# A change to a kernel

A Trainium2 kernel in Tile for eight cores. Each change is traced through the code before it is run; then its result is given, and at the end why.

## The inputs

From the reference program:

~~~python
D_MODEL = 2048
BATCH = 1
SEQ = 256
DEPTH = 1
CTX_LEN = 256
GRID_W = 64
HEAD_DIM = 64
N_Q_HEADS = D_MODEL // (2 * HEAD_DIM)
N_KV_HEADS = N_Q_HEADS // 4
ATTN_WIDTH = N_Q_HEADS * HEAD_DIM
KV_WIDTH = N_KV_HEADS * HEAD_DIM
POOL_WINDOWS = (2, 4, 8, 16)
POOL_GROUPS = len(POOL_WINDOWS)
POOL_WIDTH = D_MODEL - ATTN_WIDTH
POOL_GROUP_DIM = POOL_WIDTH // POOL_GROUPS
MIX_WIDTH = ATTN_WIDTH + POOL_WIDTH
IN_WIDTH = ATTN_WIDTH + 2 * KV_WIDTH + POOL_WIDTH
D_FF = 4 * D_MODEL
WINDOW = 128
BLOCK = 128
ROPE_BASE = 10000.0
N_MOD = 6
EPS = 1e-6
NEG_INF = -1e30
kernel_name = "hymba_style_window_gqa_pool_diffusion_block"
_drawn_inputs = setup_float32
def setup_float32(seed: int = 0) -> dict:
    key = jax.random.key(0)
    ks = jax.random.split(key, 18)
    f32 = jnp.float32
    nrm = lambda k, shape, s: jax.random.normal(k, shape, f32) * s
    return {
        "x": nrm(ks[0], (BATCH, SEQ, D_MODEL), 1.0),
        "c": nrm(ks[1], (BATCH, D_MODEL), 1.0),
        "ctx": nrm(ks[2], (BATCH, CTX_LEN, D_MODEL), 1.0),
        "c_ctx": nrm(ks[3], (D_MODEL,), 1.0),
        "norm_attn_w": 1.0 + nrm(ks[4], (DEPTH, D_MODEL), 0.02),
        "norm_mlp_w": 1.0 + nrm(ks[5], (DEPTH, D_MODEL), 0.02),
        "w_ada": nrm(ks[6], (DEPTH, D_MODEL, N_MOD * D_MODEL), 0.5 * D_MODEL ** -0.5),
        "b_ada": nrm(ks[7], (DEPTH, N_MOD * D_MODEL), 0.02),
        "w_in": nrm(ks[8], (DEPTH, D_MODEL, IN_WIDTH), D_MODEL ** -0.5),
        "attn_sink": nrm(ks[9], (DEPTH, N_Q_HEADS), 1.0),
        "pool_w": nrm(ks[10], (DEPTH, POOL_GROUPS, POOL_GROUP_DIM, POOL_GROUP_DIM), POOL_GROUP_DIM ** -0.5),
        "pool_scale": 1.0 + nrm(ks[11], (DEPTH, POOL_WIDTH), 0.1),
        "w_out": nrm(ks[12], (DEPTH, MIX_WIDTH, D_MODEL), MIX_WIDTH ** -0.5),
        "w_mlp_up": nrm(ks[13], (DEPTH, D_MODEL, D_FF), D_MODEL ** -0.5),
        "w_mlp_down": nrm(ks[14], (DEPTH, D_FF, D_MODEL), D_FF ** -0.5),
        "final_norm_w": 1.0 + nrm(ks[15], (D_MODEL,), 0.02),
    }
def setup_float32(seed=0):
    import zlib
    import numpy as np
    out = dict(_drawn_inputs(seed))
    spreads = {}
    factors = {'ctx': 3.62,
     'norm_attn_w': 8.0,
     'norm_mlp_w': 5.816,
     'attn_sink': 8.0,
     'pool_scale': 2.756,
     'final_norm_w': 2.762}
    for name, (base, spread) in spreads.items():
        noise = np.random.default_rng([zlib.crc32(name.encode()), seed]).standard_normal(out[name].shape)
        drawn = base * np.exp(spread * noise) if base else spread * noise
        out[name] = __import__('jax').numpy.asarray(drawn.astype(out[name].dtype))
    for name, factor in factors.items():
        out[name] = (out[name] * factor).astype(out[name].dtype)
    return out
def setup_inputs():
    return {k: jnp.asarray(v).astype(jnp.bfloat16) for k, v in setup_float32(0).items()}
~~~

## The kernel

This version passes the check below.

~~~python
import numpy as np
import ml_dtypes
import concourse.bass as bass
from concourse import mybir
BF = mybir.dt.bfloat16
H16 = mybir.dt.float16
F32 = mybir.dt.float32
ALU = mybir.AluOpType
ACTF = mybir.ActivationFunctionType
AX = mybir.AxisListType
ALL8 = ("core_a", "core_b", "hbm")
PAIR = ("core_a", "core_b")
EPS = 1e-6
def input_shard_spec():
    return {
        "x": (None, None, ALL8),
        "ctx": (None, None, ALL8),
        "norm_attn_w": (None, ALL8),
        "norm_mlp_w": (None, ALL8),
        "w_in": (None, ALL8, None),
        "attn_sink": (None, ALL8),
        "pool_w": (None, PAIR, None, None),
        "pool_scale": (None, PAIR),
        "w_out": (None, None, ALL8),
        "w_mlp_up": (None, None, ALL8),
        "w_mlp_down": (None, ALL8, None),
    }
def _tables():
    bf = ml_dtypes.bfloat16
    ident = np.eye(128, dtype=np.float32)
    rot = np.zeros((128, 128), np.float32)
    for m in range(128):
        d = m % 32
        if d < 16:
            rot[m + 16, m] = -1.0
        else:
            rot[m - 16, m] = 1.0
    q = np.arange(128)
    mask0 = np.where(q[None, :] > q[:, None], -1e30, 0.0).astype(np.float32)
    mask1 = np.where(q[None, :] < q[:, None], -1e30, 0.0).astype(np.float32)
    tb = np.concatenate([ident, mask0, mask1], axis=1).astype(bf)
    t = np.arange(256)
    inv = 10000.0 ** (-np.arange(0, 32, 2, dtype=np.float32) / np.float32(32))
    inv = inv.astype(np.float32)
    ang = np.zeros((128, 256), np.float32)
    for p in range(128):
        d = p % 64
        pos = (t // 64) if d < 32 else (t % 64)
        ang[p] = pos.astype(np.float32) * inv[d % 16]
    dup = np.zeros((128, 128), np.float32)
    for m in range(128):
        dup[m % 64, m] = 1.0
    t16 = np.concatenate([ident, rot, dup, np.cos(ang), np.sin(ang)], axis=1).astype(np.float16)
    pm = np.zeros((8, 128, 256), np.float32)
    for r in range(8):
        g, h = r // 2, r % 2
        w = (2, 4, 8, 16)[g]
        lo = np.clip(t - w // 2, 0, 256)
        hi = np.clip(t - w // 2 + w, 0, 256)
        s = np.arange(256)[:, None]
        P = ((s >= lo[None]) & (s < hi[None])) / (hi - lo)[None].astype(np.float64)
        P = P - np.eye(256)
        pm[r, :, 0:128] = P[h * 128 : h * 128 + 128, h * 128 : h * 128 + 128]
        halo = P[120:136, h * 128 : h * 128 + 128].copy()
        tok = np.arange(120, 136)
        halo[(tok // 128) == h] = 0
        pm[r, :, 128:256] = np.tile(halo, (8, 1))
    tl = np.zeros((128, 392), np.float32)
    for p in range(128):
        tl[p, 7 + (p % 16) * 8] = 1.0
        tl[p, 136 + (p % 16) * 8 + p // 16] = 1.0
    for j in range(8):
        tl[j, 264 + j : 392 : 8] = 1.0
    ms = np.zeros((128, 128), np.float32)
    for k in range(128):
        ms[k, (k // 8) * 8 : (k // 8) * 8 + 8] = 1.0
    return tb, t16, pm.astype(np.float16), tl.astype(bf), ms
def kernel(tc, ins, outs):
    nc = tc.nc
    tb_np, t16_np, pm_np, tl_np, ms_np = _tables()
    tb_d = nc.inline_tensor(tb_np, name="t_tb")
    t16_d = nc.inline_tensor(t16_np, name="t_t16")
    pm_d = nc.inline_tensor(pm_np, name="t_pm")
    tl_d = nc.inline_tensor(tl_np, name="t_tl")
    ms_d = nc.inline_tensor(ms_np, name="t_ms")
    sync, act, dve, pe = nc.sync, nc.scalar, nc.vector, nc.tensor
    wada = ins["w_ada"][0].rearrange("(p k) (g c) -> p k g c", p=128, g=6)
    SH_A, SC_A, G_A, SH_M, SC_M, G_M = range(6)
    SYNC = mybir.DependencyInfo(mybir.DependencyClass.Sync, mybir.DependencyReason.DATA)
    loads = []
    def ld(out, in_, gate=None, depth=3):
        i = sync.dma_start(out=out, in_=in_)
        if depth and len(loads) >= depth:
            tc.add_manual_dep(i.ins, loads[-depth].ins.name, SYNC, reason="pace")
        if gate is not None:
            tc.add_manual_dep(i.ins, gate.ins.name, SYNC, reason="gate")
        loads.append(i)
        return i
    with tc.sbuf_pool(name="main", bufs=1) as mp, tc.psum_pool(name="ps", bufs=8) as pp, tc.manual_schedule():
        def ps(name, dt=F32):
            return pp.tile([128, 512 if dt == F32 else 1024], dt, tag="ps", name=name)
        tb = mp.tile([128, 384], BF, name="tb")
        t16 = mp.tile([128, 896], H16, name="t16")
        pm = mp.tile([128, 256], H16, name="pm")
        pw = mp.tile([128, 2, 256], BF, name="pw")
        cc_raw = mp.tile([128, 2, 16], BF, name="cc_raw")
        vrow = mp.tile([1, 2306], BF, name="vrow")
        ones = mp.tile([128, 128], BF, name="ones")
        ident = tb[:, 0:128]
        ident16, rotT, dup16 = t16[:, 0:128], t16[:, 128:256], t16[0:64, 256:384]
        cosT, sinT = t16[:, 384:640], t16[:, 640:896]
        wout = mp.tile([128, 16, 256], BF, name="wout")
        wup = [mp.tile([128, 16, 256], BF, name=f"wup{i}") for i in range(4)]
        aT = [mp.tile([128, 8, 128], BF, name=f"aT{h}") for h in range(2)]
        mT = mp.tile([128, 8, 2, 128], BF, name="mT")
        zall = [mp.tile([128, 8, 2, 128], BF, name="zall0"), mp.tile([128, 8, 2, 130], BF, name="zall1")]
        ssall = [mp.tile([8, 128], F32, name=f"ssall{h}") for h in range(2)]
        e0d = mp.tile([128, 8, 4], F32, name="e0d")
        x1r = mp.tile([128, 2, 256], BF, name="x1r")
        gmb = mp.tile([128, 8, 256], BF, name="gmb")
        r4 = [[mp.tile([128, 512], BF, name=f"r4_{h}_{n}") for n in range(4)] for h in range(2)]
        fin = [mp.tile([128, 8, 256], BF, name=f"fin{h}") for h in range(2)]
        xT = mp.tile([128, 2, 256], BF, name="xT")
        mod = mp.tile([128, 6, 2, 2], F32, name="mod")
        vcol = mp.tile([128, 8], F32, name="vcol")
        sC = mp.tile([128, 16, 2], BF, name="sC")
        early = tc.sbuf_pool(name="early", bufs=1)
        ep = early.__enter__()
        xc = ep.tile([128, 4, 256], BF, name="xc")
        win_kv = ep.tile([128, 2, 512], BF, name="win_kv")
        win_q = ep.tile([128, 2, 1024], BF, name="win_q")
        win_u = ep.tile([128, 2, 1024], BF, name="win_u")
        sk = ep.tile([64, 4, 2, 512], H16, name="sk")
        sq = ep.tile([128, 8, 256], H16, name="sq")
        sv = ep.tile([128, 4, 2, 4, 64], H16, name="sv")
        su = ep.tile([128, 4, 2, 256], H16, name="su")
        suh = ep.tile([16, 4, 2, 256], H16, name="suh")
        rk = ep.tile([64, 8, 512], H16, name="rk")
        rq = ep.tile([128, 8, 256], H16, name="rq")
        rv = ep.tile([128, 8, 256], H16, name="rv")
        ru = ep.tile([128, 8, 256], H16, name="ru")
        rb = ep.tile([128, 8, 5], F32, name="rb")
        ruh = ep.tile([128, 256], H16, name="ruh")
        ld(xc[:, 0:2, :], ins["x"][0].rearrange("(t p) f -> p t f", p=128), depth=0)
        pid = sync.partition_id()
        act.dma_start(out=xc[:, 2:4, :], in_=ins["ctx"][0].rearrange("(t p) f -> p t f", p=128))
        wt = mp.tile([128, 512], BF, name="wt")
        epst = mp.tile([128, 1], F32, name="epst")
        dve.memset(epst[:], EPS)
        dve.memset(wt[:], 0.0)
        dve.memset(ones[:], 1.0)
        onef = mp.tile([1, 1], F32, name="onef")
        dve.memset(onef[:], 1.0)
        dmy = mp.tile([128, 4], F32, name="dmy")
        act.activation(dmy[:, 3:4], epst[:], ACTF.Exp)
        act.dma_start(out=cc_raw[:, 0, :], in_=ins["c"][0].rearrange("(p k) -> p k", p=128))
        act.dma_start(out=cc_raw[:, 1, :], in_=ins["c_ctx"].rearrange("(p k) -> p k", p=128))
        act.dma_start(out=tb[:], in_=tb_d[:, :])
        winv = ins["w_in"][0].rearrange("(k p) c -> p k c", p=128)
        ada = {}
        def load_ada(kind, gate=None, depth=3, halves=(0, 1)):
            for hf in halves:
                t = mp.tile([128, 8, 256], BF, tag="ada", bufs=6, name=f"ada{kind}_{hf}")
                ld(t[:], wada[:, hf * 8 : hf * 8 + 8, kind, bass.ds(pid * 256, 256)], gate=gate, depth=depth)
                ada[kind, hf] = t
        def warm(n, name):
            pw_ = ps(f"warm_{name}")
            for _ in range(n):
                pe.matmul(pw_[:], lhsT=wt[:, 0:128], rhs=wt[:], start=True, stop=True)
        G = [list(range(8))]
        shared = [e0d, rk, rq, rv, ru, ruh, rb, mT, x1r, gmb] + aT + zall + ssall + r4[0] + r4[1] + fin
        coll = tc.collective(replica_groups=G, shared_outs=[t[:] for t in shared], sems=30)
        cl = coll.__enter__()
        semi = iter(cl.sems)
        def send(dst, src, pat, rep=True, **kw):
            s = next(semi)
            k = dict(repeat=pat) if rep else dict(rearrange=pat)
            inc = cl.remote_dma_broadcast_einops(dst, src, remote_sem=s, **k, **kw)
            cl.wait_inc(s, inc, acquire=[dst])
        ss = mp.tile([128, 4], F32, name="ss")
        junk = mp.tile([128, 256], BF, name="junk")
        junkd = mp.tile([128, 256], F32, name="junkd")
        ec = mp.tile([128, 32], F32, name="ec")
        for t in range(2):
            dve.scalar_tensor_tensor(junkd[:], xc[:, t, :], 1.0, xc[:, t, :], ALU.mult, ALU.mult, accum_out=ss[:, t : t + 1])
        for t in range(2, 4):
            ss_last = act.activation(junk[:], xc[:, t, :], ACTF.Square, accum_out=ss[:, t : t + 1])
        send(e0d[:], ss[:], "R p f -> S p R f")
        act.activation(ec[:], cc_raw[:].rearrange("p a k -> p (a k)"), ACTF.Exp, scale=-1.0)
        act.activation(dmy[:, 0:1], ec[:, 0:1], ACTF.Sqrt)
        ec1 = mp.tile([128, 32], F32, name="ec1")
        dve.tensor_scalar(ec1[:], ec[:], 1.0, None, ALU.add)
        dve.reciprocal(ec1[:], ec1[:])
        dve.tensor_tensor(
            sC[:].rearrange("p k a -> p a k"), cc_raw[:], ec1[:].rearrange("p (a k) -> p a k", a=2), ALU.mult
        )
        id16 = mp.tile([128, 128], H16, name="id16")
        dve.tensor_copy(id16[:], ident)
        load_ada(SC_A, depth=0)
        ld(vrow[0:1, 1536:1792], ins["norm_attn_w"][0:1, :], depth=0, gate=ss_last)
        ld(
            vrow[0:1, 0:1536].rearrange("o (g c) -> o g c", g=6),
            ins["b_ada"].rearrange("o (g c) -> o g c", g=6)[:, :, bass.ds(pid * 256, 256)],
            depth=0,
        )
        ld(win_kv[:], winv[:, :, 1024:1536], depth=0)
        ld(win_q[:], winv[:, :, 0:1024], depth=0)
        load_ada(SH_A, depth=0, halves=(0,))
        load_ada(SH_A, depth=0, halves=(1,))
        ld(vrow[0:1, 1792:2048], ins["norm_mlp_w"][0:1, :], depth=0)
        ld(vrow[0:1, 2048:2304], ins["pool_scale"][0:1, :], depth=0)
        ld(vrow[0:1, 2304:2306], ins["attn_sink"][0:1, :], depth=0)
        ld(win_u[:], winv[:, :, 1536:2560], depth=0)
        ld(t16[:], t16_d[:, :], depth=0)
        pv = ps("pv")
        def to_col(a, b):
            for i in range(a, min(b, 6)):
                pe.matmul(pv[:, i : i + 1], lhsT=vrow[0:1, 1536 + i * 128 : 1664 + i * 128], rhs=ones[0:1, 0:1], start=True, stop=True)
            if b == 8:
                pe.matmul(pv[:, 6:8], lhsT=ones[0:1, :], rhs=vrow[0:1, 2304:2306], start=True, stop=True)
            dve.tensor_copy(vcol[:, a : min(b, 6)], pv[:, a : min(b, 6)])
            if b == 8:
                dve.tensor_scalar(vcol[:, 6:8], pv[:, 6:8], -1.0, None, ALU.mult)
        pmods = {}
        def ada_mm(kind, hfs=(0, 1)):
            if 0 in hfs:
                pmods[kind] = [ps(f"pmod{kind}_{ft}") for ft in range(2)]
            for hf in hfs:
                for ft in range(2):
                    for k in range(8):
                        pe.matmul(pmods[kind][ft][:, 0:2], lhsT=ada[kind, hf][:, k, ft * 128 : ft * 128 + 128], rhs=sC[:, hf * 8 + k, 0:2], start=(hf == 0 and k == 0), stop=False)
                    if hf:
                        pe.matmul(pmods[kind][ft][:, 0:2], lhsT=vrow[0:1, kind * 256 + ft * 128 : kind * 256 + ft * 128 + 128], rhs=ones[0:1, 0:2], start=False, stop=True)
        def ada_row(kind, k0=0, k1=16):
            if k0 == 0:
                pmods[kind] = ps(f"pmod{kind}")
                pe.matmul(pmods[kind][0:1, 0:256], lhsT=ones[0:1, 0:1], rhs=vrow[0:1, kind * 256 : kind * 256 + 256], start=True, stop=False)
            for k in range(k0, k1):
                pe.matmul(pmods[kind][0:1, 0:256], lhsT=sC[:, k, 0:1], rhs=ada[kind, k // 8][:, k % 8, :], start=False, stop=(k == 15))
            if k1 == 16:
                row = mp.tile([1, 256], F32, tag="mrow", bufs=2, name=f"mrow{kind}")
                dve.tensor_copy(row[:], pmods[kind][0:1, 0:256])
                pmods[kind] = row
        def row_to_col(kind):
            row = pmods[kind]
            pc = ps(f"pcol{kind}")
            for ft in range(2):
                pe.matmul(pc[:, ft : ft + 1], lhsT=row[0:1, ft * 128 : ft * 128 + 128], rhs=onef[0:1, 0:1], start=True, stop=True)
            dve.tensor_copy(mod[:, kind, :, 0], pc[:, 0:2])
        warm(10, "a")
        ada_mm(SC_A, (0,))
        warm(3, "b")
        rs = mp.tile([128, 4], F32, name="rs")
        dve.tensor_reduce(rs[:], e0d[:].rearrange("p r t -> p t r"), AX.X, ALU.add)
        act.activation(rs[:], rs[:], ACTF.Sqrt, bias=epst[:], scale=1.0 / 2048)
        dve.reciprocal(rs[:], rs[:])
        xn = ep.tile([128, 4, 256], H16, name="xn")
        for t in range(4):
            if t % 2:
                act.activation(xn[:, t, :], xc[:, t, :], ACTF.Copy, scale=rs[:, t : t + 1])
            else:
                dve.tensor_scalar(xn[:, t, :], xc[:, t, :], rs[:, t : t + 1], None, ALU.mult)
        to_col(0, 2)
        ada_mm(SC_A, (1,))
        amul = mp.tile([128, 2, 2], F32, name="amul")
        for ft in range(2):
            dve.tensor_scalar(amul[:, ft, :], pmods[SC_A][ft][:, 0:2], 1.0, vcol[:, ft : ft + 1], ALU.add, ALU.mult)
        warm(0, "c")
        xnT = []
        for ft in range(2):
            pt = ps(f"pt{ft}", H16)
            for t in range(4):
                pe.transpose(pt[:, t * 128 : t * 128 + 128], xn[:, t, ft * 128 : ft * 128 + 128], id16[:])
            xnT.append(pt)
        warm(0, "d")
        hT = ep.tile([128, 2, 512], H16, name="hT")
        for c in range(2):
            for ft in range(2):
                sl = slice(c * 256, c * 256 + 256)
                if ft:
                    act.activation(hT[:, ft, sl], xnT[ft][:, sl], ACTF.Copy, scale=amul[:, ft, c : c + 1])
                else:
                    dve.tensor_scalar(hT[:, ft, sl], xnT[ft][:, sl], amul[:, ft, c : c + 1], None, ALU.mult)
        for gp in range(2):
            p = ps(f"pk{gp}")
            for kt in range(2):
                pe.matmul(p[:], lhsT=win_kv[:, kt, gp * 128 : gp * 128 + 128], rhs=hT[:, kt, :], start=(kt == 0), stop=(kt == 1))
            for x in range(2):
                (dve.tensor_copy if gp else act.copy)(sk[:, 2 * gp + x, 0, :], p[64 * x : 64 * x + 64, :])
        for gp in (0, 1):
            (dve if gp else nc.gpsimd).tensor_copy(sk[:, 2 * gp : 2 * gp + 2, 1, :], sk[:, 2 * gp : 2 * gp + 2, 0, :])
        send(rk[:], sk[:].rearrange("p g h f -> p (g h) f"), "R p S f -> S p R f", rep=False)
        for i in range(4):
            p = ps(f"pq{i}")
            for j in range(2):
                for kt in range(2):
                    d = i * 2 + j
                    pe.matmul(p[:, j * 256 : j * 256 + 256], lhsT=win_q[:, kt, d * 128 : d * 128 + 128], rhs=hT[:, kt, 0:256], start=(kt == 0), stop=(kt == 1))
            (dve.tensor_copy if i >= 2 else act.copy)(sq[:, 2 * i : 2 * i + 2, :].rearrange("p a b -> p (a b)"), p[:])
        send(rq[:], sq[:], "R p S f -> S p R f", rep=False)
        sb = ep.tile([128, 8, 5], F32, name="sb")
        dve.memset(sb[:], 0.0)
        sh16 = ep.tile([128, 2, 2], H16, name="sh16")
        ada_mm(SH_A)
        for ft in range(2):
            dve.tensor_copy(sh16[:, ft, :], pmods[SH_A][ft][:, 0:2])
        to_col(2, 8)
        pb = ps("pbias")
        for S in range(8):
            for kt in range(2):
                pe.matmul(pb[:, S : S + 1], lhsT=win_q[:, kt, S * 128 : S * 128 + 128], rhs=sh16[:, kt, 0:1], start=(kt == 0), stop=(kt == 1))
        for g in range(4):
            for kt in range(2):
                pe.matmul(pb[0:64, 8 + g * 2 : 10 + g * 2], lhsT=win_kv[:, kt, g * 64 : g * 64 + 64], rhs=sh16[:, kt, :], start=(kt == 0), stop=(kt == 1))
        for g in range(4):
            for kt in range(2):
                pe.matmul(pb[0:64, 16 + g * 2 : 18 + g * 2], lhsT=win_kv[:, kt, 256 + g * 64 : 320 + g * 64], rhs=sh16[:, kt, :], start=(kt == 0), stop=(kt == 1))
        dve.tensor_copy(sb[:, :, 0], pb[:, 0:8])
        for h in range(2):
            dve.tensor_copy(sb[0:64, h::2, 1:3], pb[0:64, 8:16].rearrange("p (g c) -> p g c", g=4))
            sb_last = dve.tensor_copy(sb[0:64, h::2, 3:5], pb[0:64, 16:24].rearrange("p (g c) -> p g c", g=4))
        send(rb[:], sb[:], "R p S f -> S p R f", rep=False)
        load_ada(G_A, depth=0, halves=(0,), gate=sb_last)
        for i in range(2):
            p = ps(f"pvv{i}")
            for j in range(2):
                tt = i * 2 + j
                for kt in range(2):
                    pe.matmul(p[:, j * 256 : j * 256 + 256], lhsT=hT[:, kt, tt * 128 : tt * 128 + 128], rhs=win_kv[:, kt, 256:512], start=(kt == 0), stop=(kt == 1))
            src = p[:].rearrange("p (t g d) -> p g t d", t=2, g=4)
            (dve.tensor_copy if i else act.copy)(sv[:, :, 0, 2 * i : 2 * i + 2, :], src)
        v_last = dve.tensor_copy(sv[:, :, 1, :, :], sv[:, :, 0, :, :])
        send(rv[:], sv[:].rearrange("p g h t d -> p (g h) (t d)"), "R p S f -> S p R f", rep=False)
        ld(pm[:], pm_d[bass.ds(pid, 1), :, :].rearrange("o p c -> (o p) c"), gate=v_last, depth=0)
        ld(pw[:], ins["pool_w"][0, 0].rearrange("(k p) d -> p k d", p=128), depth=0)
        load_ada(G_A, depth=0, halves=(1,))
        load_ada(SC_M, depth=0, halves=(0,))
        def u_proj(tt, engs):
            for n in range(2):
                p = ps(f"pu{tt}{n}")
                for kt in range(2):
                    pe.matmul(p[:], lhsT=hT[:, kt, tt * 128 : tt * 128 + 128], rhs=win_u[:, kt, n * 512 : n * 512 + 512], start=(kt == 0), stop=(kt == 1))
                i = (dve.tensor_copy if engs[n] else act.copy)(su[:, 2 * n : 2 * n + 2, tt, :], p[:].rearrange("p (g c) -> p g c", g=2))
            return i
        u_proj(0, (0, 1))
        upv = ins["w_mlp_up"][0].rearrange("(k p) c -> p k c", p=128)
        def load_up(i, hf, gate=None):
            ld(wup[i][:, hf * 8 : hf * 8 + 8, :], upv[:, hf * 8 : hf * 8 + 8, i * 256 : i * 256 + 256], gate=gate)
        kf = mp.tile([128, 512], H16, name="kf")
        qf = mp.tile([128, 256], H16, name="qf")
        rp = {}
        bsum = mp.tile([128, 5], F32, name="bsum")
        vb16 = mp.tile([64, 2], H16, name="vb16")
        dve.tensor_reduce(bsum[:], rb[:].rearrange("p r f -> p f r"), AX.X, ALU.add)
        dve.tensor_copy(bsum[64:128, 1:3], bsum[0:64, 1:3])
        dve.tensor_copy(vb16[:], bsum[0:64, 3:5])
        def rope_a(psum_sum, name):
            raw = mp.tile([128, 256], H16, name=f"raw_{name}")
            act.activation(raw[:], psum_sum[:, 0:256], ACTF.Identity, bias=bsum[:, 1:2] if name == "k" else bsum[:, 0:1])
            rp[name] = raw
        def rope_b(name, dst):
            raw = rp[name]
            t1 = mp.tile([128, 256], H16, name=f"t1_{name}")
            t2 = mp.tile([128, 256], H16, name=f"t2_{name}")
            dve.tensor_tensor(t1[:], raw[:], cosT, ALU.mult)
            pr = ps(f"prot_{name}")
            pe.matmul(pr[:, 0:256], lhsT=rotT, rhs=raw[:], start=True, stop=True)
            dve.tensor_tensor(t2[:], pr[:, 0:256], sinT, ALU.mult)
            dve.tensor_tensor(dst, t1[:], t2[:], ALU.add)
        pk = ps("pksum")
        for r in range(8):
            pe.matmul(pk[:], lhsT=dup16, rhs=rk[:, r, :], start=(r == 0), stop=(r == 7))
        rope_a(pk, "k")
        pq = ps("pqsum")
        for r in range(8):
            pe.matmul(pq[:, 0:256], lhsT=ident16, rhs=rq[:, r, :], start=(r == 0), stop=(r == 7))
        rope_a(pq, "q")
        act.activation(kf[:, 256:512], pk[:, 256:512], ACTF.Identity, bias=bsum[:, 2:3])
        rope_b("k", kf[:, 0:256])
        ada_row(G_A, 0, 4)
        rope_b("q", qf[:])
        for n in range(2):
            p = ps(f"puh{n}")
            for kt in range(2):
                pe.matmul(p[0:16, :], lhsT=hT[:, kt, 120:136], rhs=win_u[:, kt, n * 512 : n * 512 + 512], start=(kt == 0), stop=(kt == 1))
            src = p[0:16, :].rearrange("p (g c) -> p g c", g=2)
            act.copy(suh[:, 2 * n : 2 * n + 2, 0, :], src)
        nc.gpsimd.tensor_copy(suh[:, :, 1, :], suh[:, :, 0, :])
        send(ruh[:], suh[:].rearrange("p g h c -> p (g h) c"), "R p S f -> S (R p) f", rep=False)
        u_last = u_proj(1, (0, 0))
        act.activation(dmy[:, 1:2], rs[:, 0:1], ACTF.Exp)
        send(ru[:], su[:].rearrange("p g h c -> p (g h) c"), "R p S f -> S p R f", rep=False)
        load_ada(SC_M, gate=u_last, halves=(1,))
        wov = ins["w_out"][0].rearrange("(k p) c -> p k c", p=128)
        for hf in (1, 0):
            ld(wout[:, hf * 8 : hf * 8 + 8, :], wov[:, hf * 8 : hf * 8 + 8, :])
        pt = ps("pt_raw", BF)
        for ft in range(2):
            for t in range(2):
                pe.transpose(pt[:, ft * 256 + t * 128 : ft * 256 + t * 128 + 128], xc[:, t, ft * 128 : ft * 128 + 128], ident)
        dve.tensor_copy(xT[:].rearrange("p a b -> p (a b)"), pt[:, 0:512])
        def v_sum():
            p = ps("pvsum")
            for r in range(8):
                pe.matmul(p[:, 0:256], lhsT=ident16, rhs=rv[:, r, :], start=(r == 0), stop=False)
            for t in range(4):
                pe.matmul(p[:, t * 64 : t * 64 + 64], lhsT=vb16[:, t // 2 : t // 2 + 1].to_broadcast([64, 128]), rhs=ident16[0:64, 0:64], start=False, stop=(t == 3))
            return p
        V = mp.tile([128, 4, 64], BF, name="V")
        units = [(tq, hd) for tq in range(2) for hd in range(2)]
        S, P = {}, {}
        sm = mp.tile([128, 4, 4], F32, name="sm")
        for i, (tq, hd) in enumerate(units):
            hs = slice(hd * 64, hd * 64 + 64)
            s = ps(f"s{tq}{hd}")
            pe.matmul(s[:], lhsT=qf[hs, tq * 128 : tq * 128 + 128], rhs=kf[hs, :], start=True, stop=False)
            o = 128 if tq == 0 else 0
            pe.matmul(s[:, o : o + 128], lhsT=ident, rhs=tb[:, 128 + tq * 128 : 256 + tq * 128], start=False, stop=True)
            S[tq, hd] = s
            if i == 2:
                ada_row(G_A, 4, 8)
        ada_row(G_A, 8, 13)
        pvs = v_sum()
        def sink_w(tq):
            ts = slice(2 * tq, 2 * tq + 2)
            dve.tensor_tensor(sm[:, 3, ts], sm[:, 1, ts], vcol[:, 6:8], ALU.subtract)
            act.activation(sm[:, 3, ts], sm[:, 3, ts], ACTF.Exp)
        def p_sums(tq):
            ts = slice(2 * tq, 2 * tq + 2)
            dve.tensor_tensor(sm[:, 2, ts], sm[:, 2, ts], sm[:, 3, ts], ALU.add)
            dve.reciprocal(sm[:, 2, ts], sm[:, 2, ts])
        for i, (tq, hd) in enumerate(units):
            s = S[tq, hd]
            dve.reduce_max(sm[:, 0, i : i + 1], s[:], AX.X)
            dve.tensor_scalar(sm[:, 1, i : i + 1], sm[:, 0, i : i + 1], -0.125, vcol[:, 6 + hd : 7 + hd], ALU.mult, ALU.min)
            Pt = mp.tile([128, 512], BF, tag="P", bufs=4, name=f"P{tq}{hd}")
            act.activation(Pt[:], s[:], ACTF.Exp, bias=sm[:, 1, i : i + 1], scale=0.125, accum_out=sm[:, 2, i : i + 1])
            P[tq, hd] = Pt
            if i == 2:
                act.copy(V[:], pvs[:, 0:256].rearrange("p (t d) -> p t d", t=4))
            if i % 2:
                sink_w(tq)
        PT = {}
        def p_transpose(i):
            tq, hd = units[i]
            pT = ps(f"pT{tq}{hd}", BF)
            for kt in range(4):
                pe.transpose(pT[:, kt * 128 : kt * 128 + 128], P[tq, hd][:, kt * 128 : kt * 128 + 128], ident)
            PT[i] = mp.tile([128, 4, 128], BF, name=f"PT{i}")
            (act.copy if i == 2 else dve.tensor_copy)(PT[i][:].rearrange("p k q -> p (k q)"), pT[:, 0:512])
        attnT = [mp.tile([128, 128], BF, name=f"attnT{tq}") for tq in range(2)]
        ot = [mp.tile([128, 128], BF, name=f"ot{tq}") for tq in range(2)]
        po = [None, None]
        def pv_mm(tq):
            po[tq] = ps(f"po{tq}")
            for hd in range(2):
                for kt in range(4):
                    pe.matmul(po[tq][:, hd * 64 : hd * 64 + 64], lhsT=PT[2 * tq + hd][:, kt, :], rhs=V[:, kt, :], start=(kt == 0), stop=(kt == 3))
        def pv_norm(tq):
            for hd in range(2):
                sc = sm[:, 2, 2 * tq + hd : 2 * tq + hd + 1]
                hs = slice(hd * 64, hd * 64 + 64)
                if tq:
                    act.activation(ot[tq][:, hs], po[tq][:, hs], ACTF.Copy, scale=sc)
                else:
                    dve.tensor_scalar(ot[tq][:, hs], po[tq][:, hs], sc, None, ALU.mult)
        def pv_out(tq):
            pt = ps(f"pot{tq}", BF)
            pe.transpose(pt[:, 0:128], ot[tq][:], ident)
            at_last = (act.copy if tq else dve.tensor_copy)(attnT[tq][:], pt[:, 0:128])
            send(aT[tq][:], attnT[tq][:], "R p t -> S p R t")
            return at_last
        pooled = mp.tile([128, 2, 128], BF, name="pooled")
        mixed = mp.tile([128, 2, 128], BF, name="mixed")
        pp_ = [ps("ppool0"), ps("ppool1")]
        def pool_mm(halo):
            for ct in range(2):
                p = pp_[ct][:, 0:128]
                if halo:
                    pe.matmul(p, lhsT=ruh[:, ct * 128 : ct * 128 + 128], rhs=pm[:, 128:256], start=False, stop=True)
                else:
                    for r in range(8):
                        pe.matmul(p, lhsT=ru[:, r, ct * 128 : ct * 128 + 128], rhs=pm[:, 0:128], start=(r == 0), stop=False)
        def pool_mix():
            pmx = ps("pmix")
            for dt in range(2):
                for ct in range(2):
                    pe.matmul(pmx[:, dt * 128 : dt * 128 + 128], lhsT=pw[:, ct, dt * 128 : dt * 128 + 128], rhs=pooled[:, ct, :], start=(ct == 0), stop=(ct == 1))
            for dt in range(2):
                act.activation(mixed[:, dt, :], pmx[:, dt * 128 : dt * 128 + 128], ACTF.Copy, scale=vcol[:, 4 + dt : 5 + dt])
        p_transpose(0)
        p_transpose(1)
        pool_mm(False)
        pool_mm(True)
        pv_mm(0)
        for ct in range(2):
            dve.tensor_copy(pooled[:, ct, :], pp_[ct][:, 0:128])
        p_transpose(2)
        p_sums(0)
        pv_norm(0)
        pool_mix()
        send(mT[:], mixed[:], "R p d t -> S p R d t")
        p_transpose(3)
        ada_row(G_A, 13, 16)
        pv_out(0)
        ada_row(SC_M, 0, 3)
        pv_mm(1)
        p_sums(1)
        pv_norm(1)
        ada_row(SC_M, 3, 8)
        at_last = pv_out(1)
        load_up(0, 0, gate=at_last)
        load_up(0, 1)
        act.activation(dmy[:, 2:3], sm[:, 2, 0:1], ACTF.Sqrt)
        early.__exit__(None, None, None)
        late = tc.sbuf_pool(name="late", bufs=1, reuse_waits="tile")
        lp = late.__enter__()
        wdn = [lp.tile([128, 8, 512], BF, name=f"wdn{i}") for i in range(4)]
        s4 = [[lp.tile([128, 512], BF, name=f"s4_{h}_{n}") for n in range(4)] for h in range(2)]
        tl = lp.tile([128, 392], BF, name="tl")
        ms = lp.tile([128, 128], F32, name="ms")
        wf8 = lp.tile([8, 256], BF, name="wf8")
        E8 = tl[0:8, 264:392]
        dnv = ins["w_mlp_down"][0].rearrange("(m p) f -> p m f", p=128)
        def load_dn(n):
            for hf in range(2):
                ld(wdn[n][:, hf * 4 : hf * 4 + 4, :], dnv[:, hf * 4 : hf * 4 + 4, n * 512 : n * 512 + 512])
        ada_row(SC_M, 8, 12)
        row_to_col(G_A)
        ada_row(SC_M, 12, 16)
        mmul = mp.tile([128, 2], F32, name="mmul")
        ones8 = mp.tile([8, 128], F32, name="ones8")
        dve.memset(ones8[:], 1.0)
        sx1 = mp.tile([128, 2, 256], BF, name="sx1")
        x1 = [mp.tile([128, 2, 128], F32, name=f"x1_{h}") for h in range(2)]
        x1b = [mp.tile([128, 2, 128], BF, name=f"x1b_{h}") for h in range(2)]
        sqx = [mp.tile([128, 2, 128], BF, name=f"sqx_{h}") for h in range(2)]
        zs = [mp.tile([128, 2, 128], BF, name=f"zs_{h}") for h in range(2)]
        shs = mp.tile([128, 2, 2], BF, name="shs")
        dve.memset(shs[:], 0.0)
        def ss_send(h):
            pss = ps(f"pss{h}")
            for ft in range(2):
                pe.matmul(pss[0:1, 0:128], lhsT=ones[:, 0:1], rhs=sqx[h][:, ft, :], start=(ft == 0), stop=(ft == 1))
            ssrow = mp.tile([1, 128], F32, name=f"ssrow{h}")
            dve.tensor_copy(ssrow[:], pss[0:1, 0:128])
            send(ssall[h][:], ssrow[:], "R p f -> S (R p) f")
        rstb = [mp.tile([128, 128], F32, name=f"rstb{h}") for h in range(2)]
        def rstd_bcast(h):
            prs = ps(f"prs{h}")
            pe.matmul(prs[:, 0:128], lhsT=ones8[:], rhs=ssall[h][:], start=True, stop=True)
            act.activation(rstb[h][:], prs[:, 0:128], ACTF.Sqrt, bias=epst[:], scale=1.0 / 2048)
            dve.reciprocal(rstb[h][:], rstb[h][:])
        for h in range(2):
            hs = slice(h * 128, h * 128 + 128)
            py = [ps(f"py{h}{ft}") for ft in range(2)]
            for ft in range(2):
                fs = slice(ft * 128, ft * 128 + 128)
                for k in range(8):
                    g, dt = k // 2, k % 2
                    pe.matmul(py[ft][:, 0:128], lhsT=wout[:, 8 + k, fs], rhs=mT[:, 2 * g + h, dt, :], start=(k == 0), stop=False)
                if h == 0 and ft == 0:
                    row_to_col(SC_M)
                    for f2 in range(2):
                        dve.tensor_scalar(mmul[:, f2 : f2 + 1], mod[:, SC_M, f2, 0:1], 1.0, vcol[:, 2 + f2 : 3 + f2], ALU.add, ALU.mult)
                for k in range(8):
                    pe.matmul(py[ft][:, 0:128], lhsT=wout[:, k, fs], rhs=aT[h][:, k, :], start=False, stop=(k == 7))
                dve.scalar_tensor_tensor(x1[h][:, ft, :], py[ft][:, 0:128], mod[:, G_A, ft, 0:1], xT[:, ft, hs], ALU.mult, ALU.add)
                z_last = act.activation(zs[h][:, ft, :], x1[h][:, ft, :], ACTF.Copy, scale=mmul[:, ft : ft + 1])
            send(zall[h][:, :, :, 0:128], zs[h][:], "R p d t -> S p R d t")
            if h == 0:
                load_ada(SH_M, gate=z_last, halves=(0,))
            act.activation(sqx[h][:], x1[h][:], ACTF.Square)
            dve.tensor_copy(x1b[h][:], x1[h][:])
            if h == 1:
                ss_send(0)
        ss_send(1)
        load_ada(SH_M, halves=(1,), gate=z_last)
        for i in range(2, 8):
            load_up(i // 2, i % 2)
        load_ada(G_M)
        load_dn(0)
        load_dn(1)
        ld(tl[:], tl_d[:, :])
        ld(ms[:], ms_d[:, :])
        ld(wf8[:], ins["final_norm_w"].rearrange("(j f) -> j f", j=8))
        load_dn(2)
        load_dn(3)
        actT = lp.tile([128, 8, 256], BF, name="actT")
        bm = mp.tile([128, 8], F32, name="bm")
        gmb_done = []
        pu = {}
        def up_mm(m, h, nz=None, ks=(0, 16)):
            nz = nz or (129 if h == 1 else 128)
            if ks[0] == 0:
                pu[m, h] = ps(f"pup{m}{h}")
            for k in range(*ks):
                pe.matmul(pu[m, h][:, 0:nz], lhsT=wup[m // 2][:, k, (m % 2) * 128 : (m % 2) * 128 + 128], rhs=zall[h][:, k // 2, k % 2, 0:nz], start=(k == 0), stop=(k == 15))
        def up_evac(m, have_bias=False):
            if not have_bias:
                dve.tensor_copy(bm[:, m : m + 1], pu[m, 1][:, 128:129])
            for h in range(2):
                t = mp.tile([128, 128], F32, tag="ut", bufs=2, name=f"ut{m}{h}")
                dve.tensor_tensor(t[:], pu[m, h][:, 0:128], rstb[h][:], ALU.mult)
                r = mp.tile([128, 128], F32, tag="ur", bufs=2, name=f"ur{m}{h}")
                act.activation(r[:], t[:], ACTF.Relu, bias=bm[:, m : m + 1])
                act.activation(actT[:, m, h * 128 : h * 128 + 128], r[:], ACTF.Square)
        def shift_send():
            row_to_col(SH_M)
            dve.tensor_copy(shs[:, :, 0:1], mod[:, SH_M, :, 0:1])
            send(zall[1][:, :, :, 128:130], shs[:], "R p d t -> S p R d t")
        def x1_send():
            for h in range(2):
                pt = ps(f"pt_x1{h}", BF)
                for ft in range(2):
                    pe.transpose(pt[:, ft * 128 : ft * 128 + 128], x1b[h][:, ft, :], ident)
                act.copy(sx1[:, h, :], pt[:, 0:256])
            send(x1r[:], sx1[:], "R (S a) h f -> S (R a) h f", rep=False)
        def bias_mm(m):
            pbm = ps(f"pbm{m}")
            for k in range(16):
                pe.matmul(pbm[:, 0:1], lhsT=wup[m // 2][:, k, (m % 2) * 128 : (m % 2) * 128 + 128], rhs=zall[1][:, k // 2, k % 2, 128:129], start=(k == 0), stop=(k == 15))
            dve.tensor_copy(bm[:, m : m + 1], pbm[:, 0:1])
        up_mm(0, 0)
        up_mm(1, 0)
        for h in range(2):
            rstd_bcast(h)
        ada_row(SH_M, 0, 8)
        up_mm(0, 1, 128)
        up_mm(1, 1, 128)
        ada_row(SH_M, 8, 16)
        x1_send()
        shift_send()
        for m, h in ((2, 0), (3, 0)):
            up_mm(m, h, ks=(0, 8))
        bias_mm(0)
        bias_mm(1)
        for m, h in ((2, 1), (3, 1)):
            up_mm(m, h, ks=(0, 8))
        up_evac(0, True)
        up_evac(1, True)
        for m, h in ((2, 0), (3, 0), (2, 1), (3, 1)):
            up_mm(m, h, ks=(8, 16))
        up_evac(2)
        up_evac(3)
        for m in range(4, 8):
            up_mm(m, 0)
            up_mm(m, 1)
            up_evac(m)
            if m == 7:
                pg = ps("pg")
                for ft in range(2):
                    pe.matmul(pg[:, ft * 128 : ft * 128 + 128], lhsT=gcol[:, ft : ft + 1].to_broadcast([128, 128]), rhs=ident, start=True, stop=True)
                gms = mp.tile([128, 256], BF, name="gms")
                dve.tensor_copy(gms[:], pg[:, 0:256])
                send(gmb[:], gms[:], "R p f -> S p R f")
            if m == 6:
                ada_row(G_M)
                row_to_col(G_M)
                gcol = mp.tile([128, 2], BF, name="gcol")
                dve.tensor_copy(gcol[:], mod[:, G_M, :, 0])
        wfr = lp.tile([128, 256], F32, name="wfr")
        def owner_prep():
            p = ps("pwf")
            pe.matmul(p[:, 0:256], lhsT=E8, rhs=wf8[:], start=True, stop=True)
            act.copy(wfr[:], p[:, 0:256])
        fs2 = [mp.tile([128, 2], F32, name=f"fs{h}") for h in range(2)]
        px2 = [None, None]
        def tail_a(h, ns, first, last):
            if first:
                px2[h] = ps(f"px2{h}")
                pe.matmul(px2[h][:, 0:256], lhsT=tl[:, 136:264], rhs=x1r[:, h, :], start=True, stop=False)
            p = px2[h]
            for j in ns:
                pe.matmul(p[:, 0:256], lhsT=tl[:, 7 - j : 135 - j], rhs=r4[h][j // 2][:, (j % 2) * 256 : (j % 2) * 256 + 256], start=False, stop=(last and j == ns[-1]))
            if last:
                act.activation(junk[:], p[:, 0:256], ACTF.Square, accum_out=fs2[h][:, 0:1])
        def tail_b(h, parts=1):
            pf = ps(f"pf{h}")
            pe.matmul(pf[:, 0:1], lhsT=ms[:], rhs=fs2[h][:, 0:1], start=True, stop=True)
            act.activation(fs2[h][:, 1:2], pf[:, 0:1], ACTF.Sqrt, bias=epst[:], scale=1.0 / 2048)
            dve.reciprocal(fs2[h][:, 1:2], fs2[h][:, 1:2])
            fo = mp.tile([128, 256], BF, name=f"fo{h}")
            dve.scalar_tensor_tensor(fo[:], px2[h][:, 0:256], fs2[h][:, 1:2], wfr[:], ALU.mult, ALU.mult)
            ov = outs[0][0, h * 128 : h * 128 + 128, :].rearrange("(t a) (j f) -> (a j) t f", a=16, j=8)
            w = 128 // parts
            for q in range(parts):
                sl = slice(q * w, q * w + w)
                send(fin[h][sl], fo[sl, :], "R p f -> S p R f")
                (act if q else sync).dma_start(out=ov[sl], in_=fin[h][sl])
        dorder = [(0, 0), (0, 1), (1, 0), (2, 0), (3, 0), (1, 1), (2, 1), (3, 1)]
        for i, (n, h) in enumerate(dorder):
            parts = 2 if i == 7 else 1
            w = 512 // parts
            for q in range(parts):
                cs_ = slice(q * w, q * w + w)
                p = ps(f"pd{n}{h}{q}")
                for m in range(8):
                    pe.matmul(p[:, 0:w], lhsT=actT[:, m, h * 128 : h * 128 + 128], rhs=wdn[n][:, m, cs_], start=(m == 0), stop=(m == 7))
                    if i == 6 and m == 4:
                        tail_b(0)
                gv = gmb[:].rearrange("p a b -> p (a b)")[:, n * 512 + q * w : n * 512 + q * w + w]
                dve.tensor_tensor(s4[h][n][:, cs_], p[:, 0:w], gv, ALU.mult)
                send(r4[h][n][:, cs_], s4[h][n][:, cs_], "R (S a) f -> S (R a) f", rep=False)
            if i == 3:
                owner_prep()
            if i == 5:
                tail_a(0, list(range(8)), True, True)
        tail_a(1, list(range(6)), True, False)
        tail_a(1, [6, 7], False, True)
        tail_b(1, 2)
        coll.__exit__(None, None, None)
        late.__exit__(None, None, None)
~~~

## The check

Each version is built for the chip and then run in the instruction-level simulator with its race detector on. The run must end, and the outputs must be finite and agree with the reference within bounds. A version can fail by a data race, a semaphore race, a deadlock, NaN or inf, wrong values, a read of memory that it has not written, or a refusal by the build. The simulator fills memory that was never written with NaN and refuses most reads of bytes that still belong to an earlier tile. Tile gives a tile its slot at its first write; tiles of one tag take their slots in the order in which the code first writes them, while other ready work may be reordered; a deadlock over slots is found when the kernel is built.

## Change 1, to the kernel above

~~~diff
--- before.py
+++ after.py
@@ -140,6 +140,7 @@
         rv = ep.tile([128, 8, 256], H16, name="rv")
         ru = ep.tile([128, 8, 256], H16, name="ru")
         rb = ep.tile([128, 8, 5], F32, name="rb")
+        rdy = ep.tile([8, 8, 2], H16, name="rdy")
         ruh = ep.tile([128, 256], H16, name="ruh")
         ld(xc[:, 0:2, :], ins["x"][0].rearrange("(t p) f -> p t f", p=128), depth=0)
         pid = sync.partition_id()
@@ -168,8 +169,8 @@
             for _ in range(n):
                 pe.matmul(pw_[:], lhsT=wt[:, 0:128], rhs=wt[:], start=True, stop=True)
         G = [list(range(8))]
-        shared = [e0d, rk, rq, rv, ru, ruh, rb, mT, x1r, gmb] + aT + zall + ssall + r4[0] + r4[1] + fin
-        coll = tc.collective(replica_groups=G, shared_outs=[t[:] for t in shared], sems=30)
+        shared = [e0d, rk, rq, rv, ru, ruh, rb, rdy, mT, x1r, gmb] + aT + zall + ssall + r4[0] + r4[1] + fin
+        coll = tc.collective(replica_groups=G, shared_ins=[sq[:]], shared_outs=[t[:] for t in shared], sems=34)
         cl = coll.__enter__()
         semi = iter(cl.sems)
         def send(dst, src, pat, rep=True, **kw):
@@ -297,7 +298,14 @@
                     d = i * 2 + j
                     pe.matmul(p[:, j * 256 : j * 256 + 256], lhsT=win_q[:, kt, d * 128 : d * 128 + 128], rhs=hT[:, kt, 0:256], start=(kt == 0), stop=(kt == 1))
             (dve.tensor_copy if i >= 2 else act.copy)(sq[:, 2 * i : 2 * i + 2, :].rearrange("p a b -> p (a b)"), p[:])
-        send(rq[:], sq[:], "R p S f -> S p R f", rep=False)
+        s_ = next(semi)
+        inc = cl.remote_dma_broadcast_einops(rdy[:], sq[0:1, :, 0:2], remote_sem=s_, repeat="R p s f -> S (R p) s f")
+        cl.wait_inc(s_, inc, acquire=[rdy[:]])
+        rdyc = ep.tile([8, 16], H16, name="rdyc")
+        nc.gpsimd.tensor_copy(rdyc[:], rdy[:].rearrange("p a b -> p (a b)"))
+        s_ = next(semi)
+        inc = cl.remote_dma_broadcast_einops(rq[:, 0, :], sq[:], remote_sem=s_, reduce="R p S f -> S p f", op=ALU.add)
+        cl.wait_inc(s_, inc, acquire=[rq[:, 0, :]], acquire_for_writing=[sq[:]])
         sb = ep.tile([128, 8, 5], F32, name="sb")
         dve.memset(sb[:], 0.0)
         sh16 = ep.tile([128, 2, 2], H16, name="sh16")
@@ -373,7 +381,7 @@
         rope_a(pk, "k")
         pq = ps("pqsum")
         for r in range(8):
-            pe.matmul(pq[:, 0:256], lhsT=ident16, rhs=rq[:, r, :], start=(r == 0), stop=(r == 7))
+            pe.matmul(pq[:, 0:256], lhsT=ident16, rhs=rq[:, 0, :], start=(r == 0), stop=(r == 0)) if r == 0 else None
         rope_a(pq, "q")
         act.activation(kf[:, 256:512], pk[:, 256:512], ACTF.Identity, bias=bsum[:, 2:3])
         rope_b("k", kf[:, 0:256])
~~~

### Trace

1. The hunks, in order.
 - `rdy = ep.tile([8, 8, 2], H16)`: new tile in the early pool, 32 bytes per partition.
 - `shared` gains `rdy`; the collective gains `shared_ins=[sq[:]]`; `sems` goes from 30 to 34.
 - The `rq` send becomes three parts: a broadcast of `sq[0:1, :, 0:2]` into `rdy`, a GpSimd copy of `rdy` into a new tile `rdyc` [8, 16], and a remote DMA with `reduce="R p S f -> S p f"`, `op=ALU.add`, into `rq[:, 0, :]`. Two semaphores come from `semi`, and `sq` gets `acquire_for_writing`.
 - The `pqsum` loop runs one matmul (r = 0) on `rq[:, 0, :]`, with start true and stop false.

2. Semaphore count. Before the change the sends are: e0d, rk, rq, rb, rv, ruh, ru (7); aT twice (9); mT (10); zall twice (12); ssall twice (14); the shift columns (15); x1r (16); gmb (17); s4, seven whole and two halves (26); fin, one and two (29). The change replaces one by two, giving 30 of 34. `next(semi)` does not run out, and each wait has its own semaphore, so no wait can be met by another transfer's increment.

3. Space. The main pool adds up to about 147,880 bytes per partition (ada 24,576, wup 32,768, r4 and fin 16,384, the rest smaller). The early pool is 62,280 before the change. Together they make 210,160. The Trainium skill's SBUF page gives about 208 KiB usable, which is 212,992. The new tiles add 32 + 32 bytes, giving 210,224. Slots round to 32 bytes, and the few dozen small tiles lose well under 1 KiB to this. About 2 KiB remains.

4. Shapes. `sq[0:1, :, 0:2]` is [1, 8, 2]. With R = 8 the pattern `S (R p) s f` gives [8, 8, 2] on each core, which is `rdy`. Row R comes from core R, so all 8 partitions are written before `rdyc` reads them. `rdy` flattens to [8, 16], matching `rdyc`. GpSimd reads and writes SBUF only. For the reduction, `sq` is [128, 8, 256] as `p S f`; core S receives [128, 256], which is `rq[:, 0, :]`.

5. Does the handshake start after all of `sq` is written? The evacuations write slots 0-1 and 2-3 on ScalarE (i = 0, 1) and 4-5 and 6-7 on VectorE (i = 2, 3). The source `sq[0:1, :, 0:2]` meets partition 0 of all eight slots, so it overlaps all four writes. Each of those instructions finishes as a whole, all 128 partitions included. A core's `rdy` message therefore says that its complete `sq` is there.

6. Does the reduction wait for that message? Its operands are `sq` and `rq[:, 0, :]`, neither of which is `rdy` or `rdyc`, so no local tile dependency links it to the GpSimd copy. The link must be queue order: `nc.gpsimd.tensor_copy(rdyc[:], ...)` holds the wait, and the reduction is written next under `tc.manual_schedule()`. The skill's DMA page puts accumulating DMAs on GpSimd, which fits this arrangement. The lines inside `remote_dma_broadcast_einops` that select its queue are not printed. If the transfer is issued on that queue after the waiting copy, each peer's `sq` write precedes the read. If it is issued elsewhere, or its dispatch passes the waiting copy, a peer's `sq` could be read while still being written. This stays as a possible race that the printed lines do not settle.

7. Can the GpSimd wait close a cycle? The Pool work ahead of it is the `sk` copy for gp = 1, which depends on local VectorE writes. Each core sends `rdy` after its own projection, with no need of a peer's `rdy`. All eight messages therefore leave, and all eight waits end. The later `suh` copy is only delayed.

8. Could `sq` be overwritten while peers read it? Its bytes go to late-pool tiles after `early.__exit__`. `acquire_for_writing=[sq[:]]` ties the reduction's count to the next writer of those bytes. No other instruction writes `sq` after the four evacuations.

9. Is `rq[:, 0, :]` ever accumulated onto unwritten bytes? Nothing clears it. The pattern is named `reduce` over R, which produces a sum of eight sources rather than an addition to an old destination. A push with accumulation would add onto NaN fill and would also lose concurrent additions, as the DMA page warns. `shared_ins=[sq[:]]` and the write hold on `sq` point instead to each destination core reading its peers' sources. The internal descriptor form is not printed.

10. The matmul. Before, r ran from 0 to 7 and summed eight slots. Now r = 0 alone runs, reading the slot that already holds the sum; slots 1 to 7 are never written and never read. `stop=(r == 7)` is false, so the group never gets its last flag. The PSUM page says that on hardware `last_mm` has no observable effect, and that hardware allows a synchronised read of a partial sum in an open group. `rope_a(pq, "q")` reads columns 0 to 255, all of which the single matmul wrote with start true. The next tenant of that bank starts with its own start flag.

11. Precision. The sum of eight fp16 partials is rounded to fp16 on arrival, where fp32 PSUM held it before. `raw_q` is H16 after bias in any case, so the result gains a rounding of about 2^-11, below the bf16 rounding of the probabilities later.

12. Weighing. Counts, shapes, space and the open matmul group hold. The riskiest access is the peers' read of `sq`. It is closed by the `rdy` message depending on all four evacuations and by the GpSimd copy standing before the reduction. The remaining danger is a race if the reduction is not held behind that copy, then a build refusal of the reducing transfer. The forecast leans narrowly to a pass, with a data race as the next most likely result.

Verdict before the run: it passes the check (chance of passing: 56 in 100).

### Result

The version passed the check.

## Why change 1 passed

A near version failed with a data race:

~~~text
concourse.bass_interp.WorkerRaceCondition: Worker process crashed during simulation: 1 (exit code 1), 2 (exit code 1), 3 (exit code 1), 4 (exit code 1), 5 (exit code 1), 6 (exit code 1), 7 (exit code 1), 8 (exit code 1)
Worker 1 raised bass_rust.RaceCondition: Multi-core race on sq_146: prior op issued by core 0, current op issued by core 7 (detected on core 0)
READ(sq_146) without proper synchronization with prior op WRITE(sq_146) which is core 0 DVE instruction #24, but this READ is only synchronized with core 0 DVE instructions through #6.
[cut]
~~~

From that version to this one:

~~~diff
--- before.py
+++ after.py
@@ -141,4 +141,5 @@
         ru = ep.tile([128, 8, 256], H16, name="ru")
         rb = ep.tile([128, 8, 5], F32, name="rb")
+        rdy = ep.tile([8, 8, 2], H16, name="rdy")
         ruh = ep.tile([128, 256], H16, name="ruh")
         ld(xc[:, 0:2, :], ins["x"][0].rearrange("(t p) f -> p t f", p=128), depth=0)
@@ -169,6 +170,6 @@
                 pe.matmul(pw_[:], lhsT=wt[:, 0:128], rhs=wt[:], start=True, stop=True)
         G = [list(range(8))]
-        shared = [e0d, rk, rq, rv, ru, ruh, rb, mT, x1r, gmb] + aT + zall + ssall + r4[0] + r4[1] + fin
-        coll = tc.collective(replica_groups=G, shared_ins=[sq[:]], shared_outs=[t[:] for t in shared], sems=30)
+        shared = [e0d, rk, rq, rv, ru, ruh, rb, rdy, mT, x1r, gmb] + aT + zall + ssall + r4[0] + r4[1] + fin
+        coll = tc.collective(replica_groups=G, shared_ins=[sq[:]], shared_outs=[t[:] for t in shared], sems=34)
         cl = coll.__enter__()
         semi = iter(cl.sems)
@@ -299,6 +300,11 @@
             (dve.tensor_copy if i >= 2 else act.copy)(sq[:, 2 * i : 2 * i + 2, :].rearrange("p a b -> p (a b)"), p[:])
         s_ = next(semi)
+        inc = cl.remote_dma_broadcast_einops(rdy[:], sq[0:1, :, 0:2], remote_sem=s_, repeat="R p s f -> S (R p) s f")
+        cl.wait_inc(s_, inc, acquire=[rdy[:]])
+        rdyc = ep.tile([8, 16], H16, name="rdyc")
+        nc.gpsimd.tensor_copy(rdyc[:], rdy[:].rearrange("p a b -> p (a b)"))
+        s_ = next(semi)
         inc = cl.remote_dma_broadcast_einops(rq[:, 0, :], sq[:], remote_sem=s_, reduce="R p S f -> S p f", op=ALU.add)
-        cl.wait_inc(s_, inc, acquire=[rq[:]], acquire_for_writing=[sq[:]])
+        cl.wait_inc(s_, inc, acquire=[rq[:, 0, :]], acquire_for_writing=[sq[:]])
         sb = ep.tile([128, 8, 5], F32, name="sb")
         dve.memset(sb[:], 0.0)
@@ -376,5 +382,5 @@
         pq = ps("pqsum")
         for r in range(8):
-            pe.matmul(pq[:, 0:256], lhsT=ident16, rhs=rq[:, 0, :], start=(r == 0), stop=(r == 7))
+            pe.matmul(pq[:, 0:256], lhsT=ident16, rhs=rq[:, 0, :], start=(r == 0), stop=(r == 0)) if r == 0 else None
         rope_a(pq, "q")
         act.activation(kf[:, 256:512], pk[:, 256:512], ACTF.Identity, bias=bsum[:, 2:3])
~~~

With `reduce=` the transfer is a pull (tools' source): each core reads its slice of `sq` out of all eight cores. The break point is therefore a peer reading `sq` before its owner has written it; a core's own dependencies cover only its own `sq`.

The near version shows this. Core 7 read `sq_146` while core 0's DVE #24 was unordered, the reader being synchronised only through #6. Counting `dve` calls in program order, #6 is the second `scalar_tensor_tensor` before the `e0d` send, and #24 is likely the `i` = 3 evacuation, which writes slots 6 and 7; core 7 pulls slot 7.

The added push sends `sq[0:1, :, 0:2]`, which overlaps all four evacuations, so a core's `rdy` row leaves only after its whole `sq` is written. `cl.wait_inc(s_, inc, acquire=[rdy[:]])` executes nothing by default; the wait falls on the reader, `nc.gpsimd.tensor_copy(rdyc[:], ...)`. The pull is written after that copy. Its queue is not printed; being held behind the copy on Pool is the likely link, and the clean run agrees with it.

Rule: a peer's read needs a cross-core order after the owner's writes. It comes from the message and the pull fact. `acquire_for_writing=[sq[:]]`, present in both versions, guards only later rewrites.

The trace in hindsight. The forecast was right. Steps 5 and 6 decided it: the message depends on all four evacuations, and the `rdyc` copy stands before the pull.

False: step 1, "start true and stop false", and step 10, "`stop=(r == 7)` is false, so the group never gets its last flag". The line reads `stop=(r == 0)`, so the one matmul sets both flags. Step 12's "open matmul group" repeats this; the group is closed. Also false: step 7, "the `sk` copy for gp = 1, which depends on local VectorE writes". `(dve if gp else nc.gpsimd)` puts the gp = 0 copy on Pool, and its source slots are written by `act.copy` on ScalarE; the conclusion of step 7 still holds, since those writes are local.

The counts of 29 and then 30 sends, 147,880, 62,280 and 210,224 bytes recount correctly. Step 6 rested on an unprinted queue choice and step 9 on a guess that the transfer pulls, which the tools' facts confirm. The run shows no race and no build refusal, so step 12's two remaining dangers did not occur; chip behaviour is not run.

To carry over. When a pushed transfer is replaced by a `reduce=` broadcast, check that something orders every peer's source write before the pull. Here that is done by a ready message overlapping all the source writes and a reader that holds back the pull, since by default `wait_inc` alone holds no engine.
